# A change to a kernel

A Trainium2 kernel in Tile. Each change is traced through the code before it is run; then its result is given, and at the end why.

## The inputs

From the reference program:

~~~python
D_MODEL = 1024
BATCH = 1
SEQ = 256
DEPTH = 2
MIX_WIDTH = D_MODEL
SGU_CHUNK = 128
SGU_WIDTH = MIX_WIDTH // 2
SGU_GROUPS = 4
SGU_GROUP_DIM = SGU_WIDTH // SGU_GROUPS
ATT_WIDTH = MIX_WIDTH - SGU_WIDTH
ATT_HEAD_DIM = 64
ATT_HEADS = ATT_WIDTH // ATT_HEAD_DIM
IDX_HEADS = 4
IDX_HEAD_DIM = 64
TOPK_MAX = 256
ROPE_THETA = 500000.0
ROPE_FRACTION = 4
D_FF = 2816
Q_BLOCK = 128
RMS_EPS = 1e-6
N_MOD = 9
OFF_SGU_U = 0
OFF_SGU_V = OFF_SGU_U + SGU_WIDTH
OFF_Q = OFF_SGU_V + SGU_WIDTH
OFF_K = OFF_Q + ATT_WIDTH
OFF_V = OFF_K + ATT_WIDTH
OFF_IQ = OFF_V + ATT_WIDTH
OFF_IK = OFF_IQ + IDX_HEADS * IDX_HEAD_DIM
OFF_IW = OFF_IK + IDX_HEAD_DIM
PROJ_WIDTH = OFF_IW + IDX_HEADS
kernel_name = "hymba_gmlp_dsa_macaron_adaln"
_drawn_inputs = setup_inputs
def setup_inputs(seed: int = 0) -> dict:
    key = jax.random.key(seed)
    ks = jax.random.split(key, 24)
    f32 = jnp.float32
    L, D = DEPTH, D_MODEL
    def nrm(k, shape, scale):
        return jax.random.normal(k, shape, f32) * scale
    x = jax.random.normal(ks[0], (BATCH, SEQ, D), f32)
    c = jax.random.normal(ks[1], (BATCH, D), f32)
    positions = (jnp.arange(SEQ, dtype=jnp.int32)[None, :]
                 + jax.random.randint(ks[2], (BATCH, 1), 0, 4096, dtype=jnp.int32))
    return {
        "x": x,
        "c": c,
        "positions": positions,
        "ada_w": nrm(ks[3], (L, D, N_MOD * D), 0.5 * D ** -0.5),
        "ada_b": nrm(ks[4], (L, N_MOD * D), 0.01),
        "norm_ffn1": 1.0 + nrm(ks[5], (L, D), 0.02),
        "ffn1_w_in": nrm(ks[6], (L, D, 2 * D_FF), D ** -0.5),
        "ffn1_w_out": nrm(ks[7], (L, D_FF, D), D_FF ** -0.5),
        "norm_mix": 1.0 + nrm(ks[8], (L, D), 0.02),
        "mix_w_in": nrm(ks[9], (L, D, PROJ_WIDTH), D ** -0.5),
        "sgu_w": nrm(ks[10], (L, SGU_GROUPS, SGU_CHUNK, SGU_CHUNK), SGU_CHUNK ** -0.5),
        "sgu_b": 1.0 + nrm(ks[11], (L, SGU_GROUPS, SGU_CHUNK), 0.02),
        "mix_w_out": nrm(ks[12], (L, MIX_WIDTH, D), MIX_WIDTH ** -0.5),
        "norm_ffn2": 1.0 + nrm(ks[13], (L, D), 0.02),
        "ffn2_w_in": nrm(ks[14], (L, D, 2 * D_FF), D ** -0.5),
        "ffn2_w_out": nrm(ks[15], (L, D_FF, D), D_FF ** -0.5),
        "final_norm": 1.0 + nrm(ks[16], (D,), 0.02),
    }
def setup_inputs(seed=0):
    import zlib
    import numpy as np
    out = dict(_drawn_inputs(seed))
    spreads = {}
    factors = {'ada_b': 3.614,
     'norm_ffn1': 8.0,
     'norm_mix': 5.031,
     'sgu_b': 8.0,
     'norm_ffn2': 8.0,
     'final_norm': 2.866}
    for name, (base, spread) in spreads.items():
        noise = np.random.default_rng([zlib.crc32(name.encode()), seed]).standard_normal(out[name].shape)
        drawn = base * np.exp(spread * noise) if base else spread * noise
        out[name] = __import__('jax').numpy.asarray(drawn.astype(out[name].dtype))
    for name, factor in factors.items():
        out[name] = (out[name] * factor).astype(out[name].dtype)
    return out
~~~

## The kernel

This version passes the check below.

~~~python
import math
from contextlib import ExitStack
import concourse.bass as bass
import concourse.tile as tile
from concourse import mybir
from concourse.masks import make_identity
from concourse._compat import with_exitstack
F32 = mybir.dt.float32
F32R = mybir.dt.float32r
I32 = mybir.dt.int32
AF = mybir.ActivationFunctionType
ALU = mybir.AluOpType
AX = mybir.AxisListType
P = 128
D = 1024
KD = D // P
DFF = 2816
KF = DFF // P
DEPTH = 2
EPS = 1e-6
NB = 11
LEADJ = 8
LAG = 6
NRAW = 8
HOLD = 3
TAIL = 3
VX = 188
ADA_D = 8
D_EVP = 0
D_V = 0
D_V2 = 0
D_K = 0
D_Q = 0
D_SC = 12
EV_D = 1
TR_D = 3
MA0 = 8
MA1 = 30
NG = 4
GW = D // NG
SJ = D // (2 * GW)
AMIX = 0
PEJ = 4
RED_ACT = 1
SCOL = 3
SPUMP = 0
FA0 = 20
FA1 = 66
NSRAW = 8
NV = 2
GAP = 0
VA1 = 5
VA2 = 1
VA3 = 4
VB1 = 5
VB2 = 0
F0 = 14
F1 = 62
ADA0_ACT = 1
COL_D = 2
YH = 2
TRL = 5
XPOS = 0
WLEAD = 0
U_IT = 7
U_KT = 10
U_QT = 14
U_S = 16
U_PT = 21
U_PV = 25
U_SG = 18
U_SO = 22
U_TA = 23
U_EA = 23
U_V = 23
U_SC = 20
U_PE = 23
U_VA = 16
TKS = 2
U_KE = 9
U_QE = 12
PQ = 1
SQ_D = 1
NEG = -3.0e38
TAKEN = -3.2e38
BIG = 1.0e30
INV_FREQ = [1.0, 0.1939227432012558, 0.03760603070259094, 0.007292664609849453,
            0.0014142135623842478, 0.00027424818836152554, 5.3182957344688475e-05,
            1.0313385246263351e-05]
C1, C2, C3 = 6.28125, 0.0019350051879882812, 3.019916050561733e-07
PI_IN = 3.1415925
@with_exitstack
def trunk(ctx, tc, x_in, c_in, pos_in, ada_w, ada_b, norm_ffn1, ffn1_w_in, ffn1_w_out,
          norm_mix, mix_w_in, sgu_w, sgu_b, mix_w_out, norm_ffn2, ffn2_w_in, ffn2_w_out,
          final_norm, out):
    nc = tc.nc
    V, S, G, T = nc.vector, nc.scalar, nc.gpsimd, nc.tensor
    ctx.enter_context(tc.manual_schedule())
    const = ctx.enter_context(tc.tile_pool(name="const", bufs=1))
    small = ctx.enter_context(tc.tile_pool(name="small", bufs=2))
    rawp = ctx.enter_context(tc.tile_pool(name="rawp", bufs=NRAW))
    hlp = ctx.enter_context(tc.tile_pool(name="hlp", bufs=NB))
    aap = ctx.enter_context(tc.tile_pool(name="aap", bufs=2))
    vecp = ctx.enter_context(tc.tile_pool(name="vecp", bufs=NV))
    bankp = ctx.enter_context(tc.tile_pool(name="bankp", bufs=1, space=bass.MemoryType.PSUM))
    banks = [bankp.tile([P, 512], F32, name=f"bank{i}") for i in range(8)]
    def take():
        return banks.pop(0)
    def give(*ts):
        banks.extend(ts)
    def bcast_row(ap_row, n):
        return bass.AP(tensor=ap_row.tensor, offset=ap_row.offset, ap=[[0, P], [1, n]])
    ident = const.tile([P, P], F32, name="ident")
    make_identity(nc, ident)
    c_raw = const.tile([P, KD], F32, name="c_raw")
    nc.sync.dma_start(c_raw, c_in.rearrange("o (p j) -> (o p) j", p=P))
    ccol = const.tile([P, KD], F32, name="ccol")
    S.activation(ccol, c_raw, AF.Silu)
    negm = const.tile([P, 2 * P], F32, name="negm")
    V.memset(negm, 1.0)
    ones = const.tile([P, P], F32R, name="ones")
    V.tensor_copy(ones, negm[:, :P])
    mhalf = const.tile([P, 16], F32, name="mhalf")[:, :1]
    G.memset(mhalf, -0.5)
    def causal_mask():
        G.memset(negm, 0.0)
        G.affine_select(out=negm, in_=negm, pattern=[[-1, 2 * P]], compare_op=ALU.is_ge, fill=NEG,
                        base=P, channel_multiplier=1)
    posi = const.tile([P, 2], I32, name="posi")
    sbT = const.tile([P, DEPTH, 4], F32, name="sbT")
    cosT = const.tile([P, 2, 16], F32, name="cosT")
    sinT = const.tile([P, 2, 16], F32, name="sinT")
    def load_small():
        for b in range(2):
            G.dma_start(posi[:, b:b + 1], pos_in[:, b * P:(b + 1) * P].rearrange("o p -> p o"))
        for l in range(DEPTH):
            G.dma_start(sbT[:, l, :], sgu_b[l].rearrange("g t -> t g"))
    def rope_tables():
        posf = small.tile([P, 2], F32, name="posf", tag="posf")
        V.tensor_copy(posf, posi)
        yield
        invt = small.tile([P, 8], F32, name="invt", tag="invt")
        for i, f in enumerate(INV_FREQ):
            V.memset(invt[:, i:i + 1], f)
            yield
        for b in range(2):
            V.tensor_scalar(ang[:, b, :], invt, posf[:, b:b + 1], None, op0=ALU.mult)
            yield
        nf = const.tile([P, 2, 8], F32, name="nf")
        ni = const.tile([P, 2, 8], I32, name="ni")
        t2 = const.tile([P, 2, 8], F32, name="t2")
        for m in (2048.0, 1.0):
            V.tensor_scalar(nf, ang, 1.0 / (2 * math.pi * m), None, op0=ALU.mult)
            yield
            V.tensor_copy(ni, nf)
            yield
            V.tensor_copy(nf, ni)
            yield
            for cc in (C1, C2, C3):
                V.scalar_tensor_tensor(ang, nf, -cc * m, ang, op0=ALU.mult, op1=ALU.add)
                yield
        V.tensor_scalar(nf, ang, math.pi, None, op0=ALU.is_gt)
        yield
        V.tensor_scalar(t2, ang, -math.pi, None, op0=ALU.is_lt)
        yield
        V.tensor_tensor(nf, nf, t2, op=ALU.subtract)
        yield
        for cc in (C1, C2, C3):
            V.scalar_tensor_tensor(ang, nf, -cc, ang, op0=ALU.mult, op1=ALU.add)
            yield
        V.tensor_scalar(ang, ang, PI_IN, -PI_IN, op0=ALU.min, op1=ALU.max)
        yield
        S.activation(sinT[:, :, 8:16], ang, AF.Sin)
        yield
        S.activation(sinT[:, :, 0:8], ang, AF.Sin, scale=-1.0)
        yield
        V.scalar_tensor_tensor(t2, ang, -1.0, ang, op0=ALU.mult, op1=ALU.max)
        yield
        V.tensor_scalar(t2, t2, -1.0, math.pi / 2, op0=ALU.mult, op1=ALU.add)
        yield
        S.activation(cosT[:, :, 0:8], t2, AF.Sin)
        yield
        S.activation(cosT[:, :, 8:16], t2, AF.Sin)
        yield
    x = [const.tile([P, D], F32, name=f"x{b}") for b in range(2)]
    xm = [const.tile([P, D], F32, name=f"xm{b}") for b in range(2)]
    cols = const.tile([P, DEPTH, 96], F32, name="cols")
    ab = const.tile([P, DEPTH, 3, 2, KD], F32, name="ab")
    accs = [None]
    hThi = const.tile([P, 2, KD, P], F32R, name="hThi")
    hTlo = const.tile([P, 2, KD, P], F32R, name="hTlo")
    ang = const.tile([P, 2, 8], F32, name="ang")
    hT = [(hThi[:, b], hTlo[:, b]) for b in range(2)]
    seq = []
    n_w = [0]
    def add_w(src, kt, cols):
        seq.append(dict(k="w", src=src, kt=kt, cols=cols))
        n_w[0] += 1
    def add_ada(l, v, kind, scale, gn):
        return [dict(k="a", l=l, v=v, j=j, kind=kind, scale=scale, gn=gn) for j in range(KD)]
    def ffn_units(w_in, w_out):
        u = []
        chunks = [(c, 512) for c in range(0, DFF - 511, 512)]
        chunks.append((len(chunks) * 512, DFF - len(chunks) * 512))
        for c0, w in chunks:
            kt = 1024 // w
            for k0 in range(0, KD, kt):
                for off in (c0, DFF + c0):
                    u.append(dict(k="w", kt=kt, cols=w,
                                  src=w_in[k0 * P:(k0 + kt) * P, off:off + w].rearrange(
                                      "(k p) c -> p k c", p=P)))
        for k in range(KF):
            u.append(dict(k="w", kt=1, cols=D, src=w_out[k * P:(k + 1) * P, :].rearrange(
                "(k p) c -> p k c", p=P)))
        return u, chunks
    MIX_CHUNKS = [("idx", 2560 - VX, 324 + VX), ("k", 1536, 512), ("q", 1024, 512), ("va", 512, 512),
                  ("u", 0, 512), ("v", 2048, 512 - VX)]
    def mix_units(w_in, w_out):
        u = []
        for _, c0, w in MIX_CHUNKS:
            for k0 in range(0, KD, 2):
                u.append(dict(k="w", kt=2, cols=w,
                              src=w_in[k0 * P:(k0 + 2) * P, c0:c0 + w].rearrange(
                                  "(k p) c -> p k c", p=P)))
        for k in range(KD):
            u.append(dict(k="w", kt=1, cols=D, src=w_out[k * P:(k + 1) * P, :].rearrange(
                "(k p) c -> p k c", p=P)))
        return u
    def weave(us, ads, lo, hi):
        res, n = [], len(ads)
        tot = max(n // KD * (KD + GAP), 1)
        pos = [lo + (hi - lo) * (i // KD * (KD + GAP) + i % KD + GAP // 2) // tot for i in range(n)]
        ai = 0
        for i, e in enumerate(us):
            while ai < n and pos[ai] <= i:
                res.append(ads[ai])
                ai += 1
            res.append(e)
        res += ads[ai:]
        return res
    def vecs(l, names):
        r = []
        for nm in names:
            kind, i = nm[0], int(nm[1])
            gn = (norm_ffn1, norm_mix, norm_ffn2)[i - 1]
            v = (i - 1) * 3 + {"B": 0, "A": 1, "G": 2}[kind]
            r += add_ada(l, v, kind, 1.0 if i == 2 else 0.5, gn[l])
        return r
    phases = []
    names = [(l, nm) for l in range(DEPTH) for nm in ("A1", "B1", "G1", "A2", "B2", "G2", "A3", "B3", "G3")][2:]
    cuts = [VA1, VA2, VA3, VB1, VB2, len(names)]
    for l in range(DEPTH):
        u1, chunks = ffn_units(ffn1_w_in[l], ffn1_w_out[l])
        u2 = mix_units(mix_w_in[l], mix_w_out[l])
        u3, _ = ffn_units(ffn2_w_in[l], ffn2_w_out[l])
        n_f = 2 * KD // (1024 // chunks[0][1]) + KF
        phases += [("f", l, 1, n_f), ("m", l, 2, len(u2)), ("f", l, 3, n_f)]
        vl = []
        for q in range(3):
            vl.append(sum((vecs(a, [nm]) for a, nm in names[:cuts[3 * l + q]]), []))
            names = names[cuts[3 * l + q]:]
        w1 = weave(u1, vl[0], FA0 if l == 0 else F0, FA1 if l == 0 else F1)
        if l == 0:
            w0 = []
            nu = 8 // NG
            for g in range(NG):
                w0 += [dict(k="s", g=g, j0=j0) for j0 in range(0, KD, SJ)]
                if WLEAD:
                    w0 += w1[0 if g == 0 else nu * (g + 1):min(8, nu * (g + 2))]
                else:
                    w0 += w1[nu * g:nu * g + nu]
            w1 = w0 + w1[8:]
        seq += w1
        seq += weave(u2, vl[1], MA0, MA1)
        seq += weave(u3, vl[2], F0, F1)
    hold = [0]
    W = []
    ring = []
    sp, dp = [0], [0]
    n_x = [0]
    n_s, n_sd, n_r, n_rd, startp = [0], [0], [0], [0], [None]
    vec = {}
    pend = []
    def defer(n, fn):
        pend.append([n, fn])
    def item_done():
        run = []
        for p_ in pend:
            p_[0] -= 1
        run = [p_ for p_ in pend if p_[0] <= 0]
        for p_ in run:
            pend.remove(p_)
        for p_ in run:
            p_[1]()
    def flush():
        while pend:
            pend.pop(0)[1]()
    def dma_fill():
        while dp[0] < len(seq):
            e = seq[dp[0]]
            if e["k"] == "s":
                if n_s[0] - n_sd[0] >= NSRAW:
                    break
                n_s[0] += 1
            else:
                if n_r[0] - n_rd[0] >= NRAW:
                    break
                n_r[0] += 1
            if e["k"] == "s":
                t = startp[0].tile([P, D], F32, name="sraw", tag="sraw")
            else:
                t = rawp.tile([P, D], F32, name="raw", tag="raw")
            e["raw"] = t
            if n_x[0] < 2 and n_s[0] == (3, 5)[n_x[0]] or e["k"] == "w" and n_x[0] < 2:
                b = n_x[0]
                nc.sync.dma_start(x[b], x_in[0, b * P:(b + 1) * P, :])
                n_x[0] += 1
            if e["k"] == "w":
                kt, cols = e["kt"], e["cols"]
                e["view"] = t[:, :kt * cols].rearrange("p (k c) -> p k c", k=kt)
                nc.sync.dma_start(e["view"], e["src"])
            elif e["k"] == "s":
                j0, c0 = e["j0"], e["g"] * GW
                for v in range(2):
                    nc.sync.dma_start(t.rearrange("p (j v c) -> p j v c", j=SJ, v=2)[:, :, v, :],
                                      ada_w[0].rearrange("(p j) c -> p j c", j=KD)[
                                          :, j0:j0 + SJ, v * D + c0:v * D + c0 + GW])
            else:
                l, v, j = e["l"], e["v"], e["j"]
                if j == KD - 1 and e["kind"] == "G":
                    e["vec"] = vecp.tile([P, D], F32, name="vec", tag="vec")
                    nc.sync.dma_start(e["vec"], bcast_row(ada_b[l, v * D:(v + 1) * D], D))
                nc.sync.dma_start(t, ada_w[l].rearrange("(p j) c -> p j c", j=KD)[
                    :, j, v * D:(v + 1) * D])
            dp[0] += 1
    def ada_finish(e, hi, lo, slot):
        def run():
            t = e["vec"]
            for h in range(2):
                sl = slice(h * 512, h * 512 + 512)
                ps = tp_tile()
                T.matmul(ps, ones, hi[:, sl], start=True, stop=False)
                T.matmul(ps, ones, lo[:, sl], start=False, stop=True)
                V.tensor_tensor(t[:, sl], ps, t[:, sl], op=ALU.add)
                give(ps)
            vec[(e["l"], e["kind"], e["v"] // 3 + 1)] = t
            ring[slot] = True
        return run
    have = set()
    def col_bias(l, i, kind, cs, k0):
        n = cs.shape[-1]
        v = (i - 1) * 3 + (kind == "A")
        bias = cols[:, l, v * KD + k0:v * KD + k0 + n]
        have.add((l, i, kind))
        if kind == "A":
            gn = cols[:, l, 72 + (i - 1) * KD + k0:72 + (i - 1) * KD + k0 + n]
            dst = ab[:, l, i - 1, 0, k0:k0 + n]
            V.scalar_tensor_tensor(dst, cs, 1.0, bias, op0=ALU.add, op1=ALU.add)
            V.tensor_tensor(dst, dst, gn, op=ALU.mult)
        else:
            V.tensor_tensor(ab[:, l, i - 1, 1, k0:k0 + n], cs, bias, op=ALU.add)
    def col_finish(e, acc):
        def run():
            cs = small.tile([P, KD], F32, name="cs", tag="cs")
            def half(h):
                ps = transposes(lambda i: acc[:, (h * 4 + i) * P:(h * 4 + i + 1) * P], 4)
                def red():
                    V.tensor_reduce(cs[:, h * 4:h * 4 + 4], ps.rearrange("p (k t) -> p k t", k=4),
                                    axis=AX.X, op=ALU.add)
                    if h == 1:
                        col_bias(e["l"], e["v"] // 3 + 1, e["kind"], cs, 0)
                evac_later(EV_D, red)
            half(0)
            defer(COL_D, lambda: half(1))
        return run
    def pump(quota=2, force=False):
        dma_fill()
        if hold[0] > 0 and not force:
            return
        while sp[0] < len(seq) and quota > 0:
            e = seq[sp[0]]
            if e["k"] == "s":
                if "done" not in e:
                    break
                sp[0] += 1
                continue
            need = e["k"] == "w" or (e["kind"] == "G" and e["j"] == KD - 1)
            r = len(ring)
            if e["k"] == "w" and not force and len(W) - wcur[0] >= lead[0]:
                break
            if need and r >= NB and not ring[r - NB]:
                assert not force, (r, ring[r - NB:], wcur, [q[0] for q in pend])
                break
            if e["k"] == "a":
                j = e["j"]
                if j == 0:
                    aacc = accs[0] = aap.tile([P, D], F32, name="aacc", tag="aacc")
                    if ADA0_ACT:
                        S.activation(aacc, e["raw"], AF.Copy, scale=ccol[:, 0:1])
                    else:
                        V.tensor_scalar(aacc, e["raw"], ccol[:, 0:1], None, op0=ALU.mult)
                else:
                    aacc = accs[0]
                    V.scalar_tensor_tensor(aacc, e["raw"], ccol[:, j:j + 1], aacc,
                                           op0=ALU.mult, op1=ALU.add)
                if j == KD - 1 and e["kind"] != "G":
                    defer(ADA_D, col_finish(e, aacc))
            if need:
                ring.append(False)
                hi = hlp.tile([P, D], F32R, name="whi", tag="whi")
                lo = hlp.tile([P, D], F32R, name="wlo", tag="wlo")
                if e["k"] == "w":
                    n = e["kt"] * e["cols"]
                    src = e["raw"][:, :n]
                    quota -= 1
                else:
                    n = D
                    src = aacc
                S.activation(hi[:, :n], src, AF.Copy)
                V.tensor_tensor(lo[:, :n], src, hi[:, :n].bitcast(F32), op=ALU.subtract)
                if e["k"] == "w":
                    e["hi"], e["lo"], e["slot"] = hi, lo, r
                    W.append(e)
                else:
                    defer(ADA_D, ada_finish(e, hi, lo, r))
            sp[0] += 1
            n_rd[0] += 1
            dma_fill()
    wcur = [0, 0]
    lead = [NB]
    def next_w(b):
        while wcur[b] >= len(W):
            pump(1, force=True)
        e = W[wcur[b]]
        wcur[b] += 1
        kt, cols = e["kt"], e["cols"]
        n = kt * cols
        return (e["hi"][:, :n].rearrange("p (k c) -> p k c", k=kt),
                e["lo"][:, :n].rearrange("p (k c) -> p k c", k=kt), e["slot"])
    def release(b, w):
        if b == 1:
            ring[w[2]] = True
    def split_T(ps, hi, lo):
        S.activation(hi, ps, AF.Copy)
        V.tensor_tensor(lo, ps, hi.bitcast(F32), op=ALU.subtract)
    def mm3(ps, ahi, alo, whi, wlo, first, last):
        T.matmul(ps, ahi, whi, start=first, stop=False)
        T.matmul(ps, ahi, wlo, start=False, stop=False)
        T.matmul(ps, alo, whi, start=False, stop=last)
    rstd = {}
    HALF = [slice(0, 512), slice(512, 1024)]
    PARTS = [slice(0, 512), slice(512, 768), slice(768, 1024)]
    ssq = {}
    def square(b, sl, first):
        if first:
            ssq[b] = [small.tile([P, 4], F32, name="ss", tag="ss"), 0]
        ss, c = ssq[b]
        S.activation(xm[b][:, sl], x[b][:, sl], AF.Square, accum_out=ss[:, c:c + 1])
        ssq[b][1] += 1
        if ssq[b][1] == 3:
            V.tensor_tensor(ss[:, 0:1], ss[:, 0:1], ss[:, 1:2], op=ALU.add)
    def finish_stats(b):
        ss, n = ssq[b]
        ms = small.tile([P, 1], F32, name="ms", tag="ms")
        V.tensor_scalar(ms, ss[:, 0:1], ss[:, n - 1:n], D * EPS, op0=ALU.add, op1=ALU.add)
        r = small.tile([P, 1], F32, name="rstd", tag="rstd")
        G.tensor_tensor(r, ms, mhalf, op=ALU.pow)
        rstd[b] = r
    def norm_scale(b, h):
        V.tensor_scalar(xm[b][:, HALF[h]], x[b][:, HALF[h]], rstd[b], D ** 0.5, op0=ALU.mult, op1=ALU.mult)
    def norm_T(b, l, i, h):
        assert (l, i, "A") in have and (l, i, "B") in have
        hi, lo = hT[b]
        ps = transposes(lambda q: xm[b][:, (h * 4 + q) * P:(h * 4 + q + 1) * P], 4)
        y = xm[b].rearrange("p (k t) -> p k t", k=KD)
        for q in range(4):
            k = h * 4 + q
            A, B = ab[:, l, i - 1, 0, k:k + 1], ab[:, l, i - 1, 1, k:k + 1]
            if h < YH:
                S.activation(y[:, k, :], ps[:, q * P:(q + 1) * P], AF.Identity, bias=B, scale=A)
            else:
                V.tensor_scalar(y[:, k, :], ps[:, q * P:(q + 1) * P], A, B, op0=ALU.mult, op1=ALU.add)
        give(ps)
        def split():
            sl = slice(h * 4, h * 4 + 4)
            S.activation(hi[:, sl, :], y[:, sl, :], AF.Copy)
            V.tensor_tensor(lo[:, sl, :], y[:, sl, :], hi[:, sl, :].bitcast(F32), op=ALU.subtract)
        return split
    def update(b, l, i, acc, sl):
        V.scalar_tensor_tensor(xm[b][:, sl], acc, 1.0 if i == 2 else 0.5, vec[(l, "G", i)][:, sl],
                               op0=ALU.mult, op1=ALU.mult)
        V.tensor_tensor(x[b][:, sl], x[b][:, sl], xm[b][:, sl], op=ALU.add)
    def final_scale(b, sl):
        V.scalar_tensor_tensor(x[b][:, sl], x[b][:, sl], D ** 0.5, fin_g[0][:, sl], op0=ALU.mult, op1=ALU.mult)
    def after_sub(b, pi):
        if pi + 1 < len(phases):
            _, l2, i2, _ = phases[pi + 1]
            finish_stats(b)
            hold[0] = HOLD
            def fin():
                for h in range(2):
                    norm_scale(b, h)
            def tr():
                for fn in [norm_T(b, l2, i2, h) for h in range(2)]:
                    fn()
            defer(1, fin)
            defer(TRL, tr)
        else:
            finish_stats(b)
            for sl in (HALF if b == 0 else PARTS)[1:]:
                final_scale(b, sl)
            V.tensor_scalar(x[b][:, HALF[0]], x[b][:, HALF[0]], rstd[b], None, op0=ALU.mult)
            nc.sync.dma_start(out[0, b * P:(b + 1) * P, HALF[0]], x[b][:, HALF[0]])
            S.activation(x[b][:, HALF[1]], x[b][:, HALF[1]], AF.Copy, scale=rstd[b])
            S.dma_start(out[0, b * P:(b + 1) * P, HALF[1]], x[b][:, HALF[1]])
    def project(b, pi, n, operand, hook):
        _, l, i, _ = phases[pi]
        final = pi + 1 == len(phases)
        parts = PARTS if final and b == 1 else HALF
        bk = [take() for _ in parts]
        acc = [t[:, :sl.stop - sl.start] for t, sl in zip(bk, parts)]
        def part(k, w, h):
            ahi, alo = operand(k)
            mm3(acc[h], ahi, alo, w[0][:, 0, parts[h]], w[1][:, 0, parts[h]], k == 0, k == n - 1)
        for k in range(n - TAIL):
            w = next_w(b)
            release(b, w)
            for h in range(len(parts)):
                part(k, w, h)
            hook(k)
            yield
        ws = [next_w(b) for _ in range(TAIL)]
        for h, sl in enumerate(parts):
            for i_ in range(TAIL):
                part(n - TAIL + i_, ws[i_], h)
                if h + 1 == len(parts):
                    release(b, ws[i_])
                if i_ == 1 and h == 0:
                    hook(n - TAIL)
                    yield
            if h < 2:
                hook(n - TAIL + h + 1)
            update(b, l, i, acc[h], sl)
            give(bk[h])
            if h == 0 and SQ_D and not final:
                defer(SQ_D, lambda b=b, sl=sl: square(b, sl, True))
            else:
                square(b, sl, h == 0)
            if final and h + 1 == len(parts):
                final_scale(b, parts[0])
            if h + 1 == len(parts):
                after_sub(b, pi)
            elif b == 1:
                hold[0] = 1 << 20
            if h != 1 or len(parts) == 2:
                yield
    def ffn_gen(b, pi, env):
        hi, lo = hT[b]
        f = 0
        for c0, w in chunks[:1]:
            kt = 1024 // w
            acc = [take() for _ in range(2)]
            for k0 in range(0, KD, kt):
                for s in range(2):
                    w_ = next_w(b)
                    wh, wl = w_[:2]
                    release(b, w_)
                    for kk in range(kt):
                        k = k0 + kk
                        mm3(acc[s][:, :w], hi[:, k, :], lo[:, k, :], wh[:, kk, :], wl[:, kk, :],
                            k == 0, k == KD - 1)
                    last = k0 + kt == KD and s == 1
                    if last:
                        def ev(acc=acc, f=f, w=w):
                            a = xm[b][:, 512:1024]
                            S.activation(a[:, :w], acc[0][:, :w], AF.Silu)
                            V.tensor_tensor(a[:, :w], a[:, :w], acc[1][:, :w], op=ALU.mult)
                            give(*acc)
                            def tr(n=w // P):
                                aThi, aTlo = env["aThi"], env["aTlo"]
                                ps = transposes(lambda i: a[:, i * P:(i + 1) * P], n)
                                def ev2():
                                    split_T(ps[:, :n * P].rearrange("p (k t) -> p k t", k=n),
                                            aThi[:, f:f + n, b, :], aTlo[:, f:f + n, b, :])
                                evac_later(EV_D, ev2)
                            defer(TR_D, tr)
                        defer(EV_D, ev)
                    yield
            f += w // P
        aThi, aTlo = env["aThi"], env["aTlo"]
        yield from project(b, pi, KF, lambda k: (aThi[:, k, b, :], aTlo[:, k, b, :]), lambda k: None)
    def joint_gen(env):
        aThi, aTlo = env["aThi"], env["aTlo"]
        f = chunks[0][1] // P
        for c0, w in chunks[1:]:
            kt, nj = 1024 // w, w // P
            acc = [take() for _ in range(nj)]
            for k0 in range(0, KD, kt):
                for s in range(2):
                    w_ = next_w(0)
                    wcur[1] = wcur[0]
                    wh, wl = w_[:2]
                    release(1, w_)
                    last = k0 + kt == KD and s == 1
                    for j in range(nj):
                        o = acc[j][:, s * 256:(s + 1) * 256]
                        sl = slice(j * P, (j + 1) * P)
                        for kk in range(kt):
                            k = k0 + kk
                            ahi, alo = hThi[:, :, k, :], hTlo[:, :, k, :]
                            first = k == 0 and s == 0
                            T.matmul(o, wh[:, kk, sl], ahi, start=first, stop=False,
                                     skip_group_check=True)
                            T.matmul(o, wh[:, kk, sl], alo, start=False, stop=False,
                                     skip_group_check=True)
                            T.matmul(o, wl[:, kk, sl], ahi, start=False, stop=k == KD - 1,
                                     skip_group_check=True)
                    if last:
                        for j in range(nj):
                            a = xm[0][:, j * 256:(j + 1) * 256]
                            S.activation(a, acc[j][:, :256], AF.Silu)
                            V.tensor_tensor(a, a, acc[j][:, 256:], op=ALU.mult)
                            give(acc[j])
                            if j % 2:
                                a2 = xm[0][:, (j - 1) * 256:(j + 1) * 256].rearrange(
                                    "p (f b t) -> p f b t", f=2, b=2)
                                split_T(a2, aThi[:, f + j - 1:f + j + 1], aTlo[:, f + j - 1:f + j + 1])
                    yield
            f += nj
    def rope(t, nh, b, pool):
        v = t.rearrange("p (h d) -> p h d", d=64)
        xr = v[:, :, 0:16]
        t1 = pool.tile([P, 8, 16], F32, name="rt", tag="rt", bufs=1)
        V.tensor_tensor(t1[:, :nh, 0:8], v[:, :, 8:16],
                        sinT[:, b:b + 1, 0:8].to_broadcast([P, nh, 8]), op=ALU.mult)
        V.tensor_tensor(t1[:, :nh, 8:16], v[:, :, 0:8],
                        sinT[:, b:b + 1, 8:16].to_broadcast([P, nh, 8]), op=ALU.mult)
        V.tensor_tensor(xr, xr, cosT[:, b:b + 1, :].to_broadcast([P, nh, 16]), op=ALU.mult)
        V.tensor_tensor(xr, xr, t1[:, :nh], op=ALU.add)
    tp_n = [0]
    tp_ev = {}
    tp_bank = {}
    def tp_tile():
        m = tp_n[0]
        tp_n[0] += 1
        if m - 2 in tp_ev:
            tp_ev.pop(m - 2)()
        t = tp_bank[m] = take()
        return t
    def evac_later(n, fn, tiles=1):
        done = []
        mine = range(tp_n[0] - tiles, tp_n[0])
        def run():
            if not done:
                done.append(1)
                fn()
                give(*[tp_bank.pop(m) for m in mine])
        for m in mine:
            tp_ev[m] = run
        if n is not None:
            defer(n, run)
        return run
    def transposes(src, n):
        ps = tp_tile()
        for i in range(n):
            T.transpose(ps[:, i * P:(i + 1) * P], src(i), ident)
        return ps
    def sgu_prep(l, env):
        wr = xm[1][:, :512].rearrange("p (g s) -> p g s", g=4)
        G.dma_start(wr, sgu_w[l].rearrange("g t s -> t g s"))
        G.affine_select(out=wr, in_=wr, pattern=[[0, 4], [-1, P]], compare_op=ALU.is_ge, fill=0.0,
                        base=0, channel_multiplier=1)
        wT = const.tile([P, 4, P], F32, name="sguT", tag="sguT")
        def fin():
            ps = transposes(lambda i: wr[:, i, :], 4)
            S.activation(wT.rearrange("p g t -> p (g t)"), ps, AF.Copy)
            give(ps)
        env["sgu_fin"] = fin
        env["sgu_T"] = wT
    def copy(dve, out, src):
        if dve:
            V.tensor_copy(out, src)
        else:
            S.activation(out, src, AF.Copy)
    def mix_gen(b, pi, env):
        _, l, _, _ = phases[pi]
        hi, lo = hT[b]
        pool = env["pool"]
        wT = sguT[l]
        nk = (b + 1) * P
        ns = b + 1
        kiT, kT, vS = env["kiT"], env["kT"], env["v"]
        hooks = {}
        def at(u, fn):
            hooks.setdefault(u, []).append(fn)
        st = {}
        def evac_idx():
            acc = st["acc_idx"]
            t = pool.tile([P, 512], F32, name="idx", tag="row", bufs=4)
            S.activation(t[:, 0:320], acc[:, VX:VX + 320], AF.Copy)
            S.activation(t[:, 384:388], acc[:, VX + 320:VX + 324], AF.Copy)
            copy(D_V2, vS[:, b, 512 - VX:512], acc[:, 0:VX])
            give(acc)
            rope(t[:, 0:320], 5, b, pool)
            S.activation(t[:, 320:384], t[:, 256:320], AF.Copy)
            st["idx"] = t
        def tr_idx():
            t = st["idx"]
            st["tp_idx"] = transposes(lambda i: t[:, i * P:(i + 1) * P], 3)
        def ev_idx():
            ps = st["tp_idx"]
            qiT = pool.tile([P, 2, P], F32, name="qiT", tag="qiT", bufs=1)
            S.activation(qiT.rearrange("p a t -> p (a t)"), ps[:, 0:2 * P], AF.Copy)
            S.activation(kiT[:, b * P:(b + 1) * P], ps[:, 2 * P:3 * P], AF.Copy)
            st["qiT"] = qiT
        def logits():
            qiT = st["qiT"]
            st["lg"] = []
            for e in range(2):
                bk = take()
                ps = bk.rearrange("p (i t) -> p i t", i=2)
                st.setdefault("lgb", []).append(bk)
                o = 64 * e
                for i in range(2):
                    T.matmul(ps[:, i, :nk], qiT[o:o + 64, i, :], kiT[o:o + 64, :nk],
                             start=True, stop=True)
                st["lg"].append(ps)
        def relu():
            rl = pool.tile([P, 4, 2 * P], F32, name="rl", tag="big")
            for e in range(2):
                S.activation(rl[:, e::2, :nk], st["lg"][e][:, :, :nk], AF.Relu)
                give(st["lgb"][e])
            st["rl"] = rl
        def score():
            rl, t = st["rl"], st["idx"]
            sc = pool.tile([P, 2 * P], F32, name="score", tag="score")
            st["sc"] = sc[:, :nk]
            prev = negm[:, 2 * P - nk:]
            for h in range(4):
                V.scalar_tensor_tensor(sc[:, :nk], rl[:, h, :nk], t[:, 384 + h:385 + h], prev,
                                       op0=ALU.mult, op1=ALU.add)
                prev = sc[:, :nk]
        def topk(r0, r1):
            sc = st["sc"]
            for r in range(r0, r1):
                m8 = small.tile([P, 8], F32, name="m8", tag="m8")
                V.max(out=m8, in_=sc)
                V.match_replace(out=sc, in_to_replace=m8, in_values=sc, imm_value=TAKEN)
        def mask():
            sc = st["sc"]
            V.scalar_tensor_tensor(sc, sc, TAKEN, negm[:, 2 * P - nk:], op0=ALU.not_equal,
                                   op1=ALU.is_gt)
        def evac_qk(nm):
            t = pool.tile([P, 512], F32, name="row", tag="row", bufs=4)
            if nm == "q":
                S.activation(t, st["acc_q"], AF.Copy, scale=0.125)
            else:
                S.activation(t, st["acc_k"], AF.Copy)
            give(st["acc_" + nm])
            rope(t, 8, b, pool)
            st[nm] = t
        def tr_qk(nm):
            t = st[nm]
            st["tp_" + nm] = transposes(lambda i: t[:, i * P:(i + 1) * P], 4)
        def ev_k():
            copy(D_K, kT[:, :, b * P:(b + 1) * P], st["tp_k"].rearrange("p (a t) -> p a t", a=4))
        def ev_q():
            qT = pool.tile([P, 4, P], F32, name="qT", tag="qT", bufs=1)
            copy(D_Q, qT.rearrange("p a t -> p (a t)"), st["tp_q"])
            st["qT"] = qT
            st["nmx"] = small.tile([P, 8], F32, name="nmx", tag="nmx")
            st["sum"] = small.tile([P, 8], F32, name="sum", tag="sum")
        def s_mm(g):
            qT = st["qT"]
            st["S_ps", g] = []
            for e in range(2):
                bk = take()
                ps = bk.rearrange("p (i t) -> p i t", i=2)
                st.setdefault(("sb", g), []).append(bk)
                o = 64 * e
                for i in range(2):
                    T.matmul(ps[:, i, :nk], qT[o:o + 64, g * 2 + i, :], kT[o:o + 64, g * 2 + i, :nk],
                             start=True, stop=True)
                st["S_ps", g].append(ps)
        def s_ev(g):
            sS = pool.tile([P, 4, 2 * P], F32, name="sS", tag="big")
            st["S", g] = sS
            for e in range(2):
                V.scalar_tensor_tensor(sS[:, e::2, :nk],
                                       st["sc"][:, None, :].to_broadcast([P, 2, nk]), -BIG,
                                       st["S_ps", g][e][:, :, :nk], op0=ALU.mult, op1=ALU.add)
                give(st["sb", g][e])
            V.tensor_reduce(st["nmx"][:, g * 4:g * 4 + 4], sS[:, :, :nk], axis=AX.X, op=ALU.max,
                            negate=True)
        def soft(g):
            sS, nmx, sm = st["S", g], st["nmx"], st["sum"]
            for hh in range(4):
                h = g * 4 + hh
                S.activation(sS[:, hh, :nk], sS[:, hh, :nk], AF.Exp, bias=nmx[:, h:h + 1],
                             accum_out=sm[:, h:h + 1])
        def recip(g):
            sm = st["sum"]
            V.reciprocal(sm[:, g * 4:g * 4 + 4], sm[:, g * 4:g * 4 + 4])
        def scale_p(g):
            sS, sm = st["S", g], st["sum"]
            for hh in range(4):
                h = g * 4 + hh
                if not D_SC >> (2 * b + g) & 1:
                    S.activation(sS[:, hh, :nk], sS[:, hh, :nk], AF.Copy, scale=sm[:, h:h + 1])
                else:
                    V.tensor_scalar(sS[:, hh, :nk], sS[:, hh, :nk], sm[:, h:h + 1], None, op0=ALU.mult)
        def tr_p(g):
            sS = st["S", g]
            st["tp_P", g] = [transposes(lambda i: sS[:, i, s * P:(s + 1) * P], 4) for s in range(ns)]
        def ev_p(g):
            pt = pool.tile([P, 4, 2, P], F32, name="PT", tag="PT")
            st["PT", g] = pt
            for s in range(ns):
                copy(D_EVP >> (2 * b + g) & 1, pt[:, :, s, :],
                     st["tp_P", g][s].rearrange("p (a t) -> p a t", a=4))
        def evac_v():
            copy(D_V, vS[:, b, :512 - VX], st["acc_v"][:, :512 - VX])
            give(st["acc_v"])
        def pv(g):
            pt = st["PT", g]
            if g == 0:
                st["pv"] = take()
            ps = st["pv"]
            for hh in range(4):
                h = g * 4 + hh
                o = 64 * (h % 2)
                for s in range(ns):
                    T.matmul(ps[o:o + 64, (h // 2) * P:(h // 2 + 1) * P],
                             vS[:, s, h * 64:(h + 1) * 64], pt[:, hh, s, :],
                             start=s == 0, stop=s == ns - 1)
        def evac_att():
            nhi, nlo = st["aout"]
            split_T(st["pv"].rearrange("p (k t) -> p k t", k=4), nhi[:, 4:8, :], nlo[:, 4:8, :])
            give(st["pv"])
        def evac_gelu(nm):
            t = pool.tile([P, 512], F32, name=nm, tag="row", bufs=4)
            S.activation(t, st["acc_" + nm], AF.Gelu)
            give(st["acc_" + nm])
            st[nm] = t
        def sgu_mm():
            va = st["va"]
            ps = take()
            for g in range(4):
                T.matmul(ps[:, g * P:(g + 1) * P], wT[:, g, :], va[:, g * P:(g + 1) * P],
                         start=True, stop=True)
            st["mixed"] = ps
        def sgu_out():
            ps, u = st["mixed"], st["u"]
            for g in range(4):
                sl = slice(g * P, (g + 1) * P)
                V.scalar_tensor_tensor(u[:, sl], ps[:, sl], sbT[:, l, g:g + 1], u[:, sl],
                                       op0=ALU.add, op1=ALU.mult)
            give(ps)
        def tr_a():
            u = st["u"]
            st["tp_a"] = transposes(lambda i: u[:, i * P:(i + 1) * P], 4)
        def ev_a():
            nhi, nlo = hT[b]
            split_T(st["tp_a"].rearrange("p (k t) -> p k t", k=4), nhi[:, 0:4, :], nlo[:, 0:4, :])
            st["aout"] = (nhi, nlo)
        def at_tr(u, tr, ue, ev, tiles=1):
            run = []
            def tr_():
                tr()
                run.append(evac_later(None, ev, tiles))
            at(u, tr_)
            at(ue, lambda: run[0]())
        at(4, evac_idx)
        at_tr(U_IT, tr_idx, U_IT + 1, ev_idx)
        at(U_IT + 2, logits)
        at(U_IT + 3, relu)
        at(U_IT + 4, score)
        for r in range(4):
            at(U_IT + 5 + r * TKS // 2, lambda r=r: topk(2 * r, 2 * r + 2))
        at(U_IT + 5 + 2 * TKS, mask)
        at(U_KE, lambda: evac_qk("k"))
        at_tr(U_KT, lambda: tr_qk("k"), U_KT + 1, ev_k)
        at(U_QE, lambda: evac_qk("q"))
        at_tr(U_QT, lambda: tr_qk("q"), U_QT + 1, ev_q)
        for g in range(2):
            at(U_S + g, lambda g=g: s_mm(g))
            at(U_S + 1 + g, lambda g=g: s_ev(g))
            at(U_S + 2 + g, lambda g=g: soft(g))
            at(U_SC - 1 + g, lambda g=g: recip(g))
            at(U_SC + g, lambda g=g: scale_p(g))
            at_tr(U_PT + g, lambda g=g: tr_p(g), U_PE + g, lambda g=g: ev_p(g), ns)
            at(U_PV, lambda g=g: pv(g))
        at(U_PV + 1, evac_att)
        at(U_VA, lambda: evac_gelu("va"))
        at(U_SG, sgu_mm)
        at(20, lambda: evac_gelu("u"))
        at(U_SO, sgu_out)
        at_tr(U_TA, tr_a, U_EA, ev_a)
        at(U_V, evac_v)
        u_i = 0
        for nm, c0, w in MIX_CHUNKS:
            acc = take()
            for k0 in range(0, KD, 2):
                w_ = next_w(b)
                wh, wl = w_[:2]
                release(b, w_)
                for kk in range(2):
                    k = k0 + kk
                    mm3(acc[:, :w], hi[:, k, :], lo[:, k, :], wh[:, kk, :], wl[:, kk, :],
                        k == 0, k == KD - 1)
                st["acc_" + nm] = acc
                for fn in hooks.get(u_i, ()):
                    fn()
                u_i += 1
                yield
        def operand(j):
            ahi, alo = st["aout"]
            return ahi[:, j, :], alo[:, j, :]
        def hook(j):
            for fn in hooks.get(u_i + j, ()):
                fn()
        yield from project(b, pi, KD, operand, hook)
    sguT = {}
    cbc = {}
    su = {}
    def start_views(g):
        su[g] = []
        for _ in range(KD // SJ):
            while seq[spos[0]]["k"] != "s":
                spos[0] += 1
            e = seq[spos[0]]
            spos[0] += 1
            e["done"] = True
            su[g] += [e["raw"][:, q * 2 * GW:(q + 1) * 2 * GW] for q in range(SJ)]
    def start_pe(g):
        for j in range(PEJ):
            T.matmul(su["dps"][g % 2], su["diag"][:, j, :], su[g][j], start=j == 0, stop=j == PEJ - 1)
    def start_acc(g, n=0):
        acc = su["acc"][:, g % 2 * 512:g % 2 * 512 + 512]
        prev = su["dps"][g % 2]
        for j in range(PEJ, KD):
            V.scalar_tensor_tensor(acc, su[g][j], ccol[:, j:j + 1], prev, op0=ALU.mult, op1=ALU.add)
            prev = acc
            if KD - 1 - j < n:
                pump(1, force=True)
        n_sd[0] += KD // SJ
        if g + 2 >= NG:
            give(su["dps"][g % 2])
    def start_col(g):
        ps = su["cps"] = tp_tile()
        for c in range(4):
            o = g % 2 * 512 + (c + 2) % 4 * P
            T.transpose(ps[:, c * P:(c + 1) * P], su["acc"][:, o:o + P], ident)
    def start_red(g):
        ps = su["cps"]
        cs = small.tile([P, KD], F32, name="cs", tag="cs")
        if RED_ACT:
            for c in range(4):
                S.activation(su["tmp"][:, 0, 0], ps[:, c * P:(c + 1) * P], AF.Copy, accum_out=cs[:, c:c + 1])
        else:
            V.tensor_reduce(cs[:, 0:4], ps.rearrange("p (k t) -> p k t", k=4), axis=AX.X, op=ALU.add)
        give(ps)
        col_bias(0, 1, "A", cs[:, 0:2], 2 * g)
        col_bias(0, 1, "B", cs[:, 2:4], 2 * g)
    def start_hT(g, b):
        xh = su["xhT"]
        for k in (2 * g, 2 * g + 1):
            A, B = ab[:, 0, 0, 0, k:k + 1], ab[:, 0, 0, 1, k:k + 1]
            S.activation(hT[b][0][:, k, :], xh[:, k, b, :], AF.Identity, bias=B, scale=A)
            V.tensor_scalar(su["tmp"][:, k - 2 * g, b, :], xh[:, k, b, :], A, B, op0=ALU.mult, op1=ALU.add)
        V.tensor_tensor(hT[b][1][:, 2 * g:2 * g + 2, :], su["tmp"][:, :, b, :],
                        hT[b][0][:, 2 * g:2 * g + 2, :].bitcast(F32), op=ALU.subtract)
    def start_x(b):
        for h in range(2):
            norm_scale(b, h)
            ps = transposes(lambda q: xm[b][:, (h * 4 + q) * P:(h * 4 + q + 1) * P], 4)
            S.activation(su["xhT"][:, h * 4:h * 4 + 4, b, :], ps.rearrange("p (k t) -> p k t", k=4), AF.Copy)
            give(ps)
    def load_cols(l):
        if l == 0:
            su["rows"] = startp[0].tile([P, DEPTH, P], F32, name="rows", tag="rows", bufs=1)
        r = su["rows"][:96, l, :]
        G.dma_start(r[:72, :], ada_b[l].rearrange("(r c) -> r c", c=P))
        for i, w in enumerate((norm_ffn1, norm_mix, norm_ffn2)):
            G.dma_start(r[72 + i * KD:72 + (i + 1) * KD, :], w[l].rearrange("(r c) -> r c", c=P))
    def col_T(l):
        ps = tp_tile()
        T.transpose(ps[:, :96], su["rows"][:96, l, :], ident[:96, :96])
        S.activation(cols[:, l, :], ps[:, :96], AF.Copy)
        give(ps)
    rope_it = rope_tables()
    fin_g = [None]
    spos = [0]
    def start(item):
        n = 8 // NG
        load_cols(0)
        su["xhT"] = startp[0].tile([P, KD, 2, P], F32, name="xhT", tag="xhT", bufs=1)
        su["tmp"] = startp[0].tile([P, 2, 2, P], F32, name="stmp", tag="stmp", bufs=1)
        su["diag"] = startp[0].tile([P, PEJ, P], F32, name="diag", tag="diag", bufs=1)
        su["acc"] = aap.tile([P, D], F32, name="aacc", tag="aacc")
        su["dps"] = [take() for _ in range(2)]
        dma_fill()
        for j in range(PEJ):
            S.activation(su["diag"][:, j, :], ident, AF.Copy, scale=ccol[:, j:j + 1])
        hold[0] = 1 << 20
        start_views(0)
        start_pe(0)
        def stats(b):
            for h in range(2):
                square(b, HALF[h], h == 0)
            finish_stats(b)
        stats(0)
        start_x(0)
        start_acc(0)
        if XPOS == 0:
            stats(1)
            start_x(1)
        col_T(0)
        load_cols(1)
        load_small()
        start_col(0)
        for g in range(NG):
            last = g + 1 == NG
            if g == 0 or not AMIX:
                pump(n, force=True)
            if not last:
                start_views(g + 1)
                start_pe(g + 1)
            start_red(g)
            start_hT(g, 0)
            if g == 0 and XPOS == 2:
                stats(1)
                start_x(1)
            start_hT(g, 1)
            if not last:
                start_acc(g + 1, n if AMIX else 0)
            else:
                hold[0] = 0
                pump(SPUMP)
            for q in range(2 * n):
                if q == SCOL and not last:
                    start_col(g + 1)
                item(q // n)
            if SCOL == 2 * n and not last:
                start_col(g + 1)
        col_T(1)
        hold[0] = 0
        causal_mask()
    gens = {}
    for pi, (kind, l, i, n) in enumerate(phases):
        with ExitStack() as es:
            env = {}
            cnt = [0, 0]
            gens = {}
            def item(b):
                if b not in gens:
                    gens[b] = (ffn_gen if kind == "f" else mix_gen)(b, pi, env)
                next(gens[b])
                cnt[b] += 1
                item_done()
                hold[0] -= 1
                if pi == 0 and cnt[0] > 10:
                    next(rope_it, None)
                pump(PQ)
            if pi == 0:
                with tc.tile_pool(name="startp", bufs=NSRAW) as sp_:
                    startp[0] = sp_
                    start(item)
            env["pool"] = es.enter_context(tc.tile_pool(name=f"ph{pi}", bufs=2))
            one = es.enter_context(tc.tile_pool(name=f"po{pi}", bufs=1))
            if kind == "f":
                env["aThi"] = one.tile([P, KF, 2, P], F32R, name="aThi")
                env["aTlo"] = one.tile([P, KF, 2, P], F32R, name="aTlo")
            else:
                env["kiT"] = one.tile([P, 2 * P], F32, name="kiT")
                env["kT"] = one.tile([P, 4, 2 * P], F32, name="kT")
                env["v"] = one.tile([P, 2, 512], F32, name="vS")
            def both(stop):
                while cnt[1] < stop:
                    if cnt[0] < stop and cnt[0] - cnt[1] <= LAG:
                        item(0)
                        if pi == len(phases) - 1 and cnt[0] == n - 10:
                            fin_g[0] = vecp.tile([P, D], F32, name="vec", tag="vec")
                            nc.sync.dma_start(fin_g[0], bcast_row(final_norm, D))
                    else:
                        item(1)
            if kind == "f":
                both(n - KF)
                lead[0] = LEADJ
                for q, _ in enumerate(joint_gen(env)):
                    item_done()
                    hold[0] -= 1
                    if pi == 0:
                        next(rope_it, None)
                        next(rope_it, None)
                    pump(2)
                    if i == 1 and q == 4:
                        sgu_prep(l, env)
                        sguT[l] = env["sgu_T"]
                        defer(6, env["sgu_fin"])
                lead[0] = NB
            both(n)
_INS = ['x', 'c', 'positions', 'ada_w', 'ada_b', 'norm_ffn1', 'ffn1_w_in', 'ffn1_w_out',
        'norm_mix', 'mix_w_in', 'sgu_w', 'sgu_b', 'mix_w_out', 'norm_ffn2', 'ffn2_w_in',
        'ffn2_w_out', 'final_norm']
_OUTS = [((1, 256, 1024), 'float32')]
def kernel(**inputs):
    import numpy as _np
    import concourse.bacc as _bacc
    import concourse.tile as _tile
    from concourse import mybir as _mybir
    from concourse.bass_utils import run_bass_kernel_spmd as _run
    nc = _bacc.Bacc("TRN2", target_bir_lowering=False, num_devices=1,
                     dynamic_dma_scratch_size=4096)
    arrays, args = {}, []
    for name in _INS:
        a = _np.ascontiguousarray(inputs[name])
        arrays[f"in_{name}_dram"] = a
        args.append(nc.dram_tensor(f"in_{name}_dram", a.shape, _mybir.dt.from_np(a.dtype),
                                   kind="ExternalInput").ap())
    for i, (shape, dtype) in enumerate(_OUTS):
        dt = _mybir.dt.from_np(_np.dtype(dtype))
        args.append(nc.dram_tensor(f"out_{i}_dram", shape, dt, kind="ExternalOutput").ap())
    with _tile.TileContext(nc) as tc:
        trunk(tc, *args)
    r = _run(nc, [arrays], core_ids=[0])
    return r.results[0]["out_0_dram"]
~~~

## The check

Each version is built for the chip and then run in the instruction-level simulator with its race detector on. The run must end, and the outputs must be finite and agree with the reference within bounds. A version can fail by a data race, a semaphore race, a deadlock, NaN or inf, wrong values, a read of memory that it has not written, or a refusal by the build. The simulator fills memory that was never written with NaN and refuses most reads of bytes that still belong to an earlier tile. Tile gives a tile its slot at its first write; tiles of one tag take their slots in the order in which the code first writes them, while other ready work may be reordered; a deadlock over slots is found when the kernel is built.

## Change 1, to the kernel above

~~~diff
--- before.py
+++ after.py
@@ -20,10 +20,10 @@
 EPS = 1e-6
 NB = 11
 LEADJ = 8
-LAG = 6
+LAG = {"f": 7, "m": 6}
 NRAW = 8
 HOLD = 3
-TAIL = 3
+TAIL = 2
 VX = 188
 ADA_D = 8
 D_EVP = 0
@@ -34,7 +34,7 @@
 D_SC = 12
 EV_D = 1
 TR_D = 3
-MA0 = 8
+MA0 = 12
 MA1 = 30
 NG = 4
 GW = D // NG
@@ -52,13 +52,13 @@
 VA1 = 5
 VA2 = 1
 VA3 = 4
-VB1 = 5
-VB2 = 0
-F0 = 14
-F1 = 62
+VB1 = 4
+VB2 = 1
+F0 = 22
+F1 = 64
 ADA0_ACT = 1
 COL_D = 2
-YH = 2
+YH = 1
 TRL = 5
 XPOS = 0
 WLEAD = 0
@@ -535,11 +535,8 @@
                 part(n - TAIL + i_, ws[i_], h)
                 if h + 1 == len(parts):
                     release(b, ws[i_])
-                if i_ == 1 and h == 0:
-                    hook(n - TAIL)
-                    yield
             if h < 2:
-                hook(n - TAIL + h + 1)
+                hook(n - TAIL + h)
             update(b, l, i, acc[h], sl)
             give(bk[h])
             if h == 0 and SQ_D and not final:
@@ -1077,7 +1074,7 @@
                 env["v"] = one.tile([P, 2, 512], F32, name="vS")
             def both(stop):
                 while cnt[1] < stop:
-                    if cnt[0] < stop and cnt[0] - cnt[1] <= LAG:
+                    if cnt[0] < stop and cnt[0] - cnt[1] <= LAG[kind]:
                         item(0)
                         if pi == len(phases) - 1 and cnt[0] == n - 10:
                             fin_g[0] = vecp.tile([P, D], F32, name="vec", tag="vec")
~~~

### Trace

**Step 1, the hunks in order.**
- `LAG = {"f": 7, "m": 6}`: block 0's lead over block 1. Touches emission order, `W`, `ring`, the 11 `whi`/`wlo` slots and the bank list.
- `TAIL = 2`: weights taken together at the end of `project`.
- `MA0 = 12`: position of the modulation units woven into the mix phases.
- `VB1 = 4`, `VB2 = 1`: one layer-1 vector moves to another phase. `F0 = 22`, `F1 = 64`: weave range of three ffn phases. Touches `aacc`, `vec`, `have`, `ring`.
- `YH = 1`: half 1 of `norm_T` moves from ScalarE to VectorE.
- `project`: the mid-tail yield goes, and the hook index becomes `n - TAIL + h`.
- `both`: reads `LAG[kind]`.

**Step 2, yields in `project`.** Does each generator still yield exactly `n` times? In ffn, the first chunk has kt=2, so 4 x 2 = 8 yields. `range(22 - 2)` gives 20 and the tail gives 2: 30. `n_f` = 16/2 + 22 = 30. Before, it was 8 + 19 + 1 + 2 = 30. The final block 1 has three parts and yields at h=0 and h=2 only, again 2. Mix: 24 + 6 + 2 = 32 = `len(u2)`. No StopIteration arises and no tail is left unrun.

**Step 3, hooks.** In mix, `hook(0..5)` runs in the loop, then `hook(6)` and `hook(7)`. Every offset is covered once. The latest registrations are `U_PV` = 25 and `U_PV + 1` = 26, which are hooks 1 and 2. `operand(4)` reads `nhi[:, 4:8]`, written by `evac_att` at hook 2, two items earlier. `st["aout"]` is set at `U_EA` = 23, before `operand(0)`.

**Step 4, the 11 hi/lo slots.** Can the forced pump hit `assert not force`? `item(0)` runs while the lead is at most 7, so the lead peaks at 8. At an ordinary item with cnt0=c, cnt1 is at least c-7, so weights c-7..c make 8 entries. At the tail, cnt0=n-2 and cnt1 is at least n-9; block 0 takes up to weight n-1, so n-9..n-1 is 9 entries. The old numbers (lead 6, tail 3) also gave 9. A G vector adds one entry. Can two lie in one window? G last rows are 24 ads apart, and at 42/32 units each (46/40 in phase 0) that is at least 27 units. The window is therefore at most 10, under `NB` = 11. In the joint part `release(1, w_)` frees each weight at once.

**Step 5, an unreleased G slot.** With l=0 ffn2 holding 32 ads, the last G1 row sits at 22 + 42*31//32 = 62. Its ring entry needs weight 51 released, which is cnt1=16 with cnt0 near 24. About 20 item calls follow in the phase, and `ADA_D` needs 8. It is released before the next phase draws on it.

**Step 6, the moved vectors.** After removing the first two, the cuts 5,1,4,4,1 give (1,A2),(1,B2),(1,G2),(1,A3) in ffn1 of layer 1, (1,B3) in its mix, and (1,G3) last.
- Does `norm_T`'s assertion for (1,3,"B") hold? In mix the rows sit at 12,14,16,18,21,23,25,27. The last is pumped once weight 26 is in `W`, at cnt0 about 23. Then 8 + 2 + 1 item calls, roughly six block-0 items, bring `col_bias` near cnt0=29. `norm_T` comes after item 32 plus more calls. Layer 0's (0,B3) had its last row at 27 with `MA0` = 8 too.
- B1 of layer 1 ends at unit 52 and B2 at 22 + 42*15//32 = 41: both in time.

**Step 7, `vec[(l, "G", i)]`.** The last phase is the tight one: 8 ads, last at 22 + 42*7//8 = 58. Its entry needs weight 47 released, so cnt1=12 and cnt0=20. The first `update` of block 0 is in item 28. Eight block-0 items and nine block-1 items lie between, against 8 needed; no KeyError. (0,G3) ends at unit 31 and (1,G2) at 52, each before its use.
`vecp` has two slots. G1(1) takes G2(0)'s slot after the mix update; G2(1) takes G3(0)'s. `fin_g` and G3(1), in either order, take those of G1(1) and G2(1), both already read.

**Step 8, `aacc`, two slots.** Could a third accumulator be written before the first one's deferred transposes are emitted? Nine ad steps separate X's last row from Z's first: 9 x 42/32 = 11.8 units, at one call per unit in the joint part. `ADA_D + COL_D` = 10 calls. Phase 0, unchanged, has 9 x 46/40 = 10.35, so the new spacing is looser than that one.

**Step 9, ordering at phase edges.** Is `hT[1]` written before block 1's first item? `TRL` = 5 counts the finishing item, so four block-0 items suffice; 8 run in ffn and 7 in mix. Block 0's own `tr` needs four further calls and about eight block-1 items remain. In `both(8)` block 0 now runs all eight items before block 1. `ev` is deferred by 1, so it fires at that item's own `item_done` and gives both banks; `tr` fires during block 1's items. `joint_gen` rewrites `xm[0]` only at its eighth unit. Phase 0 has run its 8 items in `start`, so the first `both` does nothing.

**Step 10, banks.** `take()` pops from eight. The ffn start holds 2 at most for block 0, then 2 for block 1, plus tp tiles. The projects hold 2 + 2, or 2 + 3 at the end, plus a pair of tp tiles: at most 7. The mix lead is unchanged. `project` in mix still takes two banks at its first item and gives them in its last two items. Layer 1's mix gains one column finish, at the place where layer 0's mix has it.

**Step 11, `YH = 1`.** `V.tensor_scalar(y, ps, A, B, mult, add)` has one PSUM tensor input, two fp32 [P,1] SBUF scalars and fp32 SBUF output. The Trainium skill (PSUM page) allows VectorE one PSUM tensor input. It computes the same A*x+B. `split` is called after both halves, and Tile orders ScalarE's read after VectorE's write. `A` and `B` come from `ab`, guarded by the `have` assertion.

**Step 12, statistics.** `defer(SQ_D, square(..., True))` fires in item n-2's own `item_done`, before item n-1's `square(b, sl, False)`. `ssq[b]` exists in time.

**Step 13, weighing.** No fault was found. The riskiest new access is the last-phase read of `vec[(1, "G", 3)]` in `update`, with its row at unit 58; `defer(ADA_D, ada_finish(e, hi, lo, r))` closes it, 8 calls against about 16. Next is the tail's demand on the ring, 10 of 11. The forecast is that the version passes; the remaining doubt is a bank or slot peak in the mix phases that was compared with layer 0, not fully enumerated.

Verdict before the run: it passes the check (chance of passing: 90 in 100).

### Result

The version passed the check. It also gave the right result on a Trainium2 chip.

## Why change 1 passed

A near version deadlocked:

~~~text
DeadlockException: Deadlock detected!
Tile sS_2845 (needed by I-2846, InstTensorScalarPtr from kernel.py::786) is waiting for a slot of tag 'big' of pool 'ph1' (bufs=2); all of that tag's slots are held by rl_2822, sS_2805.
Tile raw_2869 (needed by I-2870, InstDMACopy from kernel.py::321) is waiting for a slot of tag 'raw' (without tag= or offset=, a tile's tag is its name) of pool 'rawp' (bufs=8); all of that tag's slots are held by raw_2672, raw_2696, raw_2727, raw_2746, raw_2761, raw_2797, raw_2814, raw_2833.
If the tiles on a line above must be live at the same time, raise bufs= for their tag or give some of them another tag.
  line 1121, in kernel: with _tile.TileContext(nc) as tc:
~~~

From that version to this one:

~~~diff
--- before.py
+++ after.py
@@ -21,5 +21,5 @@
 NB = 11
 LEADJ = 8
-LAG = 7
+LAG = {"f": 7, "m": 6}
 NRAW = 8
 HOLD = 3
@@ -35,5 +35,5 @@
 EV_D = 1
 TR_D = 3
-MA0 = 8
+MA0 = 12
 MA1 = 30
 NG = 4
@@ -53,6 +53,6 @@
 VA2 = 1
 VA3 = 4
-VB1 = 5
-VB2 = 0
+VB1 = 4
+VB2 = 1
 F0 = 22
 F1 = 64
@@ -1075,5 +1075,5 @@
             def both(stop):
                 while cnt[1] < stop:
-                    if cnt[0] < stop and cnt[0] - cnt[1] <= LAG:
+                    if cnt[0] < stop and cnt[0] - cnt[1] <= LAG[kind]:
                         item(0)
                         if pi == len(phases) - 1 and cnt[0] == n - 10:
~~~

The tight place is tag `big` (pool default `bufs=2`), shared by `rl` and `sS` of both blocks. Each block writes `rl` at hook 10 (`U_IT + 3`) and reads it last in `score`, hook 11. It writes `sS` at hooks 17 and 18 (`U_S + 1 + g`) and holds the first until `tr_p` at 21.

The near version used `LAG = 7` in mix too. Block 0 runs item 17 when `cnt[1]` is 10, then block 1 runs its item 10, then block 0 its item 18. The writes come as `sS`, block 1's `rl`, second `sS`. That matches the message: `sS_2845` waits while `rl_2822` and `sS_2805` hold both slots. The reads that free them, block 1's `score` and block 0's `tr_p`, are written later. The stuck `raw_2869` is likely a consequence.

Here `LAG[kind]` gives mix 6. Block 0 reaches item 17 only at `cnt[1]` = 11, so `rl` comes first. Block 1's item 11 then runs `score` and frees it before block 0's item 18. The original kernel was protected by the same 6 for all phases. The rule, that first writes of one tag follow code order, comes from the task's description of Tile, and the message shows it. `MA0`, `VB1` and `VB2` also differ, but do not move these hooks; each alone was not run.

The trace in hindsight. The deciding words are in step 10, "The mix lead is unchanged": 6 before and after, which keeps the `big` order. The trace used them only for banks; it never named `big`, `rl` or `sS`, nor asked what 7 would do in mix. Recounted: 30 and 32 yields, 9 plus 1 ring entries against 11, last rows at 27, 58 and 62, aacc spacing 11.8 against 10 calls, 7 banks at most in the projects. Step 13 left a mix "bank or slot peak" as "compared with layer 0, not fully enumerated"; that was the real risk, and the pass settles it for these settings. Its chosen riskiest access, `vec[(1, "G", 3)]`, is safe but was not the narrow spot.

To carry over. Under `tc.manual_schedule()`, when a change alters how far one interleaved generator runs ahead of another, list the first writes and last reads of each tag that both share, in emitted order, at the old and new lead, and check that no first write needs a slot whose freeing read is emitted later on the same engine or waits for work behind that write.
